# Order of the expert-row dot products, their weights and the scheduled jobs within each slot of the late stage, on VectorE and ScalarE

A Trainium2 kernel in raw Bass, reviewed for correctness before it was run.

## The reference

~~~python
import jax, jax.numpy as jnp
from jax import lax
import numpy as np
D_MODEL = 1024
BATCH = 1
SEQ = 1024
DEPTH = 1
PLE_DIM = 256
BLOCK = 128
EPS = 1e-6
ROPE_THETA = 10000.0
RET_HEADS = 4
RET_DK = 128
RET_DV = 128
RET_QKW = RET_HEADS * RET_DK
RET_VW = RET_HEADS * RET_DV
SGU_GROUPS = 4
SGU_GROUP_CH = 128
SGU_WIDTH = SGU_GROUPS * SGU_GROUP_CH
ATT_HEADS = 8
ATT_KV_HEADS = 2
ATT_DH = 64
ATT_GROUP = ATT_HEADS // ATT_KV_HEADS
ATT_QW = ATT_HEADS * ATT_DH
ATT_KVW = ATT_KV_HEADS * ATT_DH
WINDOW = 128
NEG_INF = -1e30
PEER_HEADS = 8
PEER_KEYS = 128
PEER_EXPERTS = PEER_KEYS * PEER_KEYS
PEER_QDIM = 256
PEER_TOPK = 16
IN_WIDTHS = (RET_QKW, RET_QKW, RET_VW, RET_VW,
             SGU_WIDTH, SGU_WIDTH,
             ATT_QW, ATT_KVW, ATT_KVW,
             D_MODEL, D_MODEL, D_MODEL)
D_IN = sum(IN_WIDTHS)
kernel_name = 'hybrid_retention_sgu_swa_peer_encoder'
def rms_norm(x, g):
    xf = x.astype(jnp.float32)
    y = xf * lax.rsqrt(jnp.mean(xf * xf, axis=-1, keepdims=True) + EPS)
    return (y * g.astype(jnp.float32)).astype(x.dtype)
def rope_tables(seq, dim):
    inv = 1.0 / (ROPE_THETA ** (jnp.arange(0, dim, 2, dtype=jnp.float32) / dim))
    ang = jnp.arange(seq, dtype=jnp.float32)[:, None] * inv[None, :]
    return jnp.cos(ang), jnp.sin(ang)
def apply_rope(x, cos, sin):
    x1, x2 = jnp.split(x.astype(jnp.float32), 2, axis=-1)
    c = cos[None, :, None, :]
    s = sin[None, :, None, :]
    return jnp.concatenate([x1 * c - x2 * s, x2 * c + x1 * s], axis=-1).astype(x.dtype)
def split_columns(z):
    offs = [int(o) for o in np.cumsum(IN_WIDTHS)[:-1]]
    return jnp.split(z, offs, axis=-1)
def retention_chunkwise(q, k, v, log_gamma, strict):
    B, H, S, dk = q.shape
    dv = v.shape[-1]
    C = BLOCK
    N = S // C
    qc = q.reshape(B, H, N, C, dk)
    kc = k.reshape(B, H, N, C, dk)
    vc = v.reshape(B, H, N, C, dv)
    idx = jnp.arange(C, dtype=jnp.float32)
    diff = idx[:, None] - idx[None, :]
    mask = (diff > 0) if strict else (diff >= 0)
    lg = log_gamma[:, None, None]
    decay = jnp.where(mask[None], jnp.exp(lg * jnp.maximum(diff, 0.0)[None]), 0.0)
    scores = jnp.einsum('bhncd,bhnjd->bhncj', qc, kc) * decay[None, :, None]
    out_inner = jnp.einsum('bhncj,bhnje->bhnce', scores, vc)
    k_w = jnp.exp(log_gamma[:, None] * (C - 1 - idx)[None, :])
    kv = jnp.einsum('bhncd,hc,bhnce->bhnde', kc, k_w, vc)
    chunk_decay = jnp.exp(log_gamma * C)[None, :, None, None]
    def step(state, kv_n):
        return state * chunk_decay + kv_n, state
    _, prev = lax.scan(step, jnp.zeros((B, H, dk, dv), jnp.float32), jnp.moveaxis(kv, 2, 0))
    prev = jnp.moveaxis(prev, 0, 2)
    q_w = jnp.exp(log_gamma[:, None] * (idx + 1.0)[None, :])
    out_cross = jnp.einsum('bhncd,hc,bhnde->bhnce', qc, q_w, prev)
    return (out_inner + out_cross).reshape(B, H, S, dv)
def retention_branch(q, k, v, g, decay_logit, gn_gain, cos, sin):
    B, S, _ = q.shape
    q = apply_rope(q.reshape(B, S, RET_HEADS, RET_DK), cos, sin)
    k = apply_rope(k.reshape(B, S, RET_HEADS, RET_DK), cos, sin)
    v = v.reshape(B, S, RET_HEADS, RET_DV)
    qh = jnp.transpose(q, (0, 2, 1, 3)).astype(jnp.float32)
    kh = jnp.transpose(k, (0, 2, 1, 3)).astype(jnp.float32) * (RET_DK ** -0.5)
    vh = jnp.transpose(v, (0, 2, 1, 3)).astype(jnp.float32)
    log_g = jax.nn.log_sigmoid(decay_logit.astype(jnp.float32))
    fwd = retention_chunkwise(qh, kh, vh, log_g[0], strict=False)
    bwd = retention_chunkwise(qh[:, :, ::-1], kh[:, :, ::-1], vh[:, :, ::-1], log_g[1], strict=True)[:, :, ::-1]
    y = jnp.transpose(fwd + bwd, (0, 2, 1, 3))
    y = y * lax.rsqrt(jnp.mean(y * y, axis=-1, keepdims=True) + EPS)
    y = (y * gn_gain.astype(jnp.float32).reshape(RET_HEADS, RET_DV)).reshape(B, S, RET_VW)
    return (jax.nn.silu(g.astype(jnp.float32)) * y).astype(q.dtype)
def sgu_branch(u, v, ln_g, ln_b, w_s, b_s):
    B, S, _ = u.shape
    N = S // BLOCK
    uf = jax.nn.gelu(u.astype(jnp.float32), approximate=False)
    vf = jax.nn.gelu(v.astype(jnp.float32), approximate=False)
    mu = jnp.mean(vf, axis=-1, keepdims=True)
    var = jnp.mean(jnp.square(vf - mu), axis=-1, keepdims=True)
    vf = (vf - mu) * lax.rsqrt(var + EPS) * ln_g.astype(jnp.float32) + ln_b.astype(jnp.float32)
    vf = vf.reshape(B, N, BLOCK, SGU_GROUPS, SGU_GROUP_CH)
    mixed = jnp.einsum('gij,bnjgc->bnigc', w_s.astype(jnp.float32), vf)
    mixed = mixed + jnp.transpose(b_s.astype(jnp.float32))[None, None, :, :, None]
    return (uf * mixed.reshape(B, S, SGU_WIDTH)).astype(u.dtype)
def window_attention(q, k, v, q_gain, k_gain, sink, cos, sin):
    B, S, _ = q.shape
    N = S // BLOCK
    q = apply_rope(rms_norm(q.reshape(B, S, ATT_HEADS, ATT_DH), q_gain), cos, sin)
    k = apply_rope(rms_norm(k.reshape(B, S, ATT_KV_HEADS, ATT_DH), k_gain), cos, sin)
    v = v.reshape(B, S, ATT_KV_HEADS, ATT_DH)
    pad = ((0, 0), (BLOCK, BLOCK), (0, 0), (0, 0))
    kp = jnp.pad(k, pad).reshape(B, N + 2, BLOCK, ATT_KV_HEADS, ATT_DH)
    vp = jnp.pad(v, pad).reshape(B, N + 2, BLOCK, ATT_KV_HEADS, ATT_DH)
    kb = jnp.concatenate([kp[:, :-2], kp[:, 1:-1], kp[:, 2:]], axis=2)
    vb = jnp.concatenate([vp[:, :-2], vp[:, 1:-1], vp[:, 2:]], axis=2)
    qb = q.reshape(B, N, BLOCK, ATT_KV_HEADS, ATT_GROUP, ATT_DH)
    s = jnp.einsum('bnikgd,bnjkd->bnkgij', qb.astype(jnp.float32), kb.astype(jnp.float32)) * (ATT_DH ** -0.5)
    qpos = jnp.arange(BLOCK)[:, None] + BLOCK
    kpos = jnp.arange(3 * BLOCK)[None, :]
    abs_k = jnp.arange(N)[:, None, None] * BLOCK - BLOCK + kpos[None]
    valid = (jnp.abs(qpos - kpos)[None] <= WINDOW) & (abs_k >= 0) & (abs_k < S)
    s = jnp.where(valid[None, :, None, None], s, NEG_INF)
    sk = sink.astype(jnp.float32).reshape(ATT_KV_HEADS, ATT_GROUP)[None, None, :, :, None, None]
    m = jnp.maximum(jnp.max(s, axis=-1, keepdims=True), sk)
    e = jnp.exp(s - m)
    prob = e / (jnp.sum(e, axis=-1, keepdims=True) + jnp.exp(sk - m))
    o = jnp.einsum('bnkgij,bnjkd->bnikgd', prob, vb.astype(jnp.float32))
    return o.reshape(B, S, ATT_QW).astype(q.dtype)
def peer_ffn(xn, wq, sub_keys, u_tab, v_tab):
    B, S, D = xn.shape
    xb = xn.reshape(-1, BLOCK, D)
    kf = sub_keys.astype(jnp.float32)
    def block(xt):
        T = xt.shape[0]
        q = (xt @ wq).astype(jnp.float32).reshape(T, PEER_HEADS, 2, PEER_QDIM // 2)
        s = jnp.einsum('thpc,hpkc->thpk', q, kf)
        s1, i1 = lax.top_k(s[:, :, 0], PEER_TOPK)
        s2, i2 = lax.top_k(s[:, :, 1], PEER_TOPK)
        cand_s = (s1[..., :, None] + s2[..., None, :]).reshape(T, PEER_HEADS, PEER_TOPK * PEER_TOPK)
        cand_e = (i1[..., :, None] * PEER_KEYS + i2[..., None, :]).reshape(T, PEER_HEADS, PEER_TOPK * PEER_TOPK)
        top_s, sel = lax.top_k(cand_s, PEER_TOPK)
        eid = jnp.take_along_axis(cand_e, sel, axis=-1)
        gate = jax.nn.softmax(top_s, axis=-1)
        act = jax.nn.gelu(jnp.einsum('thkd,td->thk', u_tab[eid], xt).astype(jnp.float32), approximate=False)
        w = (gate * act).astype(xt.dtype)
        return jnp.einsum('thk,thkd->td', w, v_tab[eid])
    return lax.map(block, xb).reshape(B, S, D)
def setup_inputs(seed: int = 0) -> dict:
    key = jax.random.key(seed)
    ks = jax.random.split(key, 26)
    nrm = lambda k, shp, sc: jax.random.normal(k, shp, jnp.float32) * sc
    gain = lambda k, shp: 1.0 + 0.05 * jax.random.normal(k, shp, jnp.float32)
    base_decay = jnp.log(2.0 ** (5.0 + jnp.arange(RET_HEADS, dtype=jnp.float32)) - 1.0)
    return {
        'x': nrm(ks[0], (BATCH, SEQ, D_MODEL), 1.0),
        'p': nrm(ks[1], (DEPTH, BATCH, SEQ, PLE_DIM), 1.0),
        'norm_mix': gain(ks[2], (DEPTH, D_MODEL)),
        'w_in': nrm(ks[3], (DEPTH, D_MODEL, D_IN), D_MODEL ** -0.5),
        'ret_decay': base_decay[None, None, :] + nrm(ks[4], (DEPTH, 2, RET_HEADS), 0.1),
        'ret_norm': gain(ks[5], (DEPTH, RET_VW)),
        'sgu_ln_g': gain(ks[6], (DEPTH, SGU_WIDTH)),
        'sgu_ln_b': nrm(ks[7], (DEPTH, SGU_WIDTH), 0.05),
        'sgu_w': nrm(ks[8], (DEPTH, SGU_GROUPS, BLOCK, BLOCK), BLOCK ** -0.5),
        'sgu_b': 1.0 + nrm(ks[9], (DEPTH, SGU_GROUPS, BLOCK), 0.1),
        'att_q_norm': gain(ks[10], (DEPTH, ATT_DH)),
        'att_k_norm': gain(ks[11], (DEPTH, ATT_DH)),
        'att_sink': nrm(ks[12], (DEPTH, ATT_HEADS), 0.5),
        'w_proj_ret': nrm(ks[13], (DEPTH, RET_VW, D_MODEL), RET_VW ** -0.5),
        'w_proj_sgu': nrm(ks[14], (DEPTH, SGU_WIDTH, D_MODEL), SGU_WIDTH ** -0.5),
        'w_proj_att': nrm(ks[15], (DEPTH, ATT_QW, D_MODEL), ATT_QW ** -0.5),
        'w_out': nrm(ks[16], (DEPTH, D_MODEL, D_MODEL), D_MODEL ** -0.5),
        'norm_ffn': gain(ks[17], (DEPTH, D_MODEL)),
        'peer_wq': nrm(ks[18], (DEPTH, D_MODEL, PEER_HEADS * PEER_QDIM), D_MODEL ** -0.5),
        'peer_keys': nrm(ks[19], (DEPTH, PEER_HEADS, 2, PEER_KEYS, PEER_QDIM // 2), (PEER_QDIM // 2) ** -0.5),
        'peer_u': nrm(ks[20], (DEPTH, PEER_EXPERTS, D_MODEL), D_MODEL ** -0.5),
        'peer_v': nrm(ks[21], (DEPTH, PEER_EXPERTS, D_MODEL), PEER_HEADS ** -0.5),
        'norm_ple': gain(ks[22], (DEPTH, D_MODEL)),
        'ple_gate': nrm(ks[23], (DEPTH, D_MODEL, D_MODEL), D_MODEL ** -0.5),
        'ple_proj': nrm(ks[24], (DEPTH, PLE_DIM, D_MODEL), PLE_DIM ** -0.5),
    }
def reference(x, p, norm_mix, w_in, ret_decay, ret_norm, sgu_ln_g, sgu_ln_b, sgu_w, sgu_b,
              att_q_norm, att_k_norm, att_sink, w_proj_ret, w_proj_sgu, w_proj_att, w_out,
              norm_ffn, peer_wq, peer_keys, peer_u, peer_v, norm_ple, ple_gate, ple_proj):
    S = x.shape[1]
    cos_r, sin_r = rope_tables(S, RET_DK)
    cos_a, sin_a = rope_tables(S, ATT_DH)
    h = x
    for i in range(DEPTH):
        xn = rms_norm(h, norm_mix[i])
        (q_r, k_r, v_r, g_r, u_s, v_s, q_a, k_a, v_a,
         gate_r, gate_s, gate_a) = split_columns(xn @ w_in[i])
        y_r = retention_branch(q_r, k_r, v_r, g_r, ret_decay[i], ret_norm[i], cos_r, sin_r)
        y_s = sgu_branch(u_s, v_s, sgu_ln_g[i], sgu_ln_b[i], sgu_w[i], sgu_b[i])
        y_a = window_attention(q_a, k_a, v_a, att_q_norm[i], att_k_norm[i], att_sink[i], cos_a, sin_a)
        merged = (jax.nn.sigmoid(gate_r) * (y_r @ w_proj_ret[i])
                  + jax.nn.sigmoid(gate_s) * (y_s @ w_proj_sgu[i])
                  + jax.nn.sigmoid(gate_a) * (y_a @ w_proj_att[i]))
        h = h + merged @ w_out[i]
        h = h + peer_ffn(rms_norm(h, norm_ffn[i]), peer_wq[i], peer_keys[i], peer_u[i], peer_v[i])
        h = h + jax.nn.sigmoid(rms_norm(h, norm_ple[i]) @ ple_gate[i]) * (p[i] @ ple_proj[i])
    return h
_drawn_inputs = setup_inputs
def setup_inputs(seed=0):
    import zlib
    import numpy as np
    out = dict(_drawn_inputs(seed))
    spreads = {}
    factors = {'att_q_norm': 6.827, 'att_k_norm': 6.717, 'att_sink': 8.0, 'norm_ple': 6.931}
    for name, (base, spread) in spreads.items():
        noise = np.random.default_rng([zlib.crc32(name.encode()), seed]).standard_normal(out[name].shape)
        drawn = base * np.exp(spread * noise) if base else spread * noise
        out[name] = __import__('jax').numpy.asarray(drawn.astype(out[name].dtype))
    for name, factor in factors.items():
        out[name] = (out[name] * factor).astype(out[name].dtype)
    return out
~~~

## The kernel before

This version passed the check below.

Parts that the change does not touch are left out, as marked.

~~~python
from contextlib import ExitStack
import numpy as np
import concourse.bass as bass
from concourse import mybir
from concourse.alu_op_type import AluOpType as ALU
F32 = mybir.dt.float32
BF16 = mybir.dt.bfloat16
U32 = mybir.dt.uint32
ACT = mybir.ActivationFunctionType
AX = mybir.AxisListType
P = 128
S, D = 1024, 1024
T = S // P
DC = D // P
assert DC == T
EPS = 1e-6
RH, RD = 4, 128
RW = RH * RD
G, GC = 4, 128
AH, AKV, AD = 8, 2, 64
AW, AKW = AH * AD, AKV * AD
WIN = 3 * P
NEG = -1e30
PH, PK, PC, TOPK = 8, 128, 128, 16
NSEL = PH * TOPK
CAND = TOPK * TOPK
PLE = 256
HB = 512
KEPT = 3
NR = 4 * (RD // 2)
NA = 2 * (AD // 2)
FIRST = 1
SLOTS = 12
SCRATCH = 8192
class Semaphores:
    def __init__(self):
        self.taken = []
    def new(self, nc, name):
        self.taken.append((name, nc.alloc_semaphore(name)))
        return self.taken[-1][1]
    def prime(self, nc):
        for name, semaphore in self.taken:
            if not name.rstrip("0123456789").endswith(("_in", "_step")):
                nc.gpsimd.sem_inc(semaphore, FIRST)
        nc.all_engine_barrier()
# ... lines 46 to 84 left out
class Decays:
    def __init__(self, A, R, sem, sb):
        K = 2 * RH
# ... lines 88 to 100 left out
    def scalar_part(self, act):
        Z = self.Z
# ... lines 103 to 135 left out
def keys_stage(nc, A, R, X):
    NW = 2 * RW + 2 * AKW
    with ExitStack() as ctx:
        sem = lambda n: R["semaphores"].new(nc, "k_" + n)
        sb = lambda n, s: ctx.enter_context(nc.sbuf_tensor("k_" + n, s, F32))
        pb = lambda n, s: ctx.enter_context(nc.psum_tensor("k_" + n, s, F32))
# ... lines 142 to 155 left out
        Z = {n: sem(n) for n in ("rms_ready square_ready xs_ready xt_done xnt_ready k_done v_done a_done v_ready va_ready k_ready kt_done "
# ... lines 157 to 334 left out
def branches_stage(nc, A, R, X):
    Q_A, Q_R, G_R = (n * HB for n in range(KEPT))
    with ExitStack() as ctx:
        sem = lambda n: R["semaphores"].new(nc, "b_" + n)
        sb = lambda n, s: ctx.enter_context(nc.sbuf_tensor("b_" + n, s, F32))
        pb = lambda n: ctx.enter_context(nc.psum_tensor("b_" + n, [P, HB], F32))
# ... lines 341 to 361 left out
        Z = {n: sem(n) for n in names}
# ... lines 363 to 403 left out
        def _(pe):
# ... lines 405 to 438 left out
            def tile(t, before):
# ... lines 440 to 483 left out
                for out, done, left, right in ((p5, "inner_done", st, lambda hs: v[:, hs]), (p6, "cross_b_done", qt, lambda hs: R["state_b"][:, t + 1, hs]),
                                               (p7, "cross_f_done", qt, lambda hs: R["state_f"][:, t, hs])):
                    if out is p6:
                        pe.wait_ge(Z["states_ready"], 1 + FIRST)
                    if out is p7:
                        pe.wait_ge(Z["ya_t_ready"], t + FIRST)
                    for h in range(RH):
# ... lines 491 to 634 left out
GROUPS = ((0, 1), (2, 3, 4), (5, 6, 7))
PAIRS = T * NSEL // 2
HEAD_PAIRS = TOPK // 2
RING = 4
CHUNK = 2048
UNITS = 6
DIAGS = 3
TENSOR_ROWS = 2 * ((1, 3, 5, 7),) + 3 * ((1, 3, 5, 6, 7),) + 3 * ((1, 2, 3, 5, 6, 7),)
ACCS = 3
SPARE = len(GROUPS[0])
PLE_TILES = ((0, 1), (2, 3, 4, 5, 6, 7))
PROLOGUE_US = 6.5
OPENING = ((("xt", 0, 0), 0), (("query", 0, 0), 1), (("xt", 0, 1), 1), (("qturn", 0, 0), 2), (("score", 0, 0), 3), (("query", 0, 1), 4), (("query", 0, 2), 5))
# ... lines 648 to 655 left out
class Plan:
# ... lines 657 to 673 left out
    def count(self):
# ... lines 675 to 684 left out
        for job in self.jobs:
            if job.head is not None and job.head < job.slot:
                self.tails[job.slot].append(job)
                self.heads[job.head].append((job, True))
            else:
                self.heads[job.slot].append((job, False))
    def take(self, source, *indices):
        first = len(self.chunks)
        self.chunks += [(source, n) for n in indices]
        return first
    def group(self, g):
        tiles = GROUPS[g]
        k = len(tiles)
        for kind, first in (("vs", 0), ("us", 2)):
            c = self.take("w_late", first, first + 1)
            for i in range(k):
                self.add((g, i), kind, 6.9, pa=1, chunk=c, n_chunks=2, g=g, i=i)
# ... lines 702 to 763 left out
    def place(self):
        slot, used = 0, 0.0
        jobs = iter([job for job in self.jobs if job.t is None])
        for job in jobs:
            if used >= PROLOGUE_US:
# ... lines 769 to 775 left out
        for key, after in OPENING:
            self.of[key].slot = slot + after
        self.first = slot + 6
        rest = [job for job in jobs if job.slot is None]
        us, at = 0.0, float(self.first)
        of_group = [sum(job.us for job in rest if job.g == g) for g in range(len(GROUPS))]
        rate = [PROLOGUE_US] + [0.0] * (len(GROUPS) - 1)
        begin = self.first + of_group[0] / PROLOGUE_US
        for g in range(1, len(GROUPS)):
            end = self.first + GROUPS[g][0] * NSEL // 2 - 2 * HEAD_PAIRS - 8
            rate[g] = of_group[g] / (end - begin)
            begin = self.first + len(PLE_TILES[0]) * NSEL // 2 + 8
        for job in rest:
            if job.g == 2:
# ... lines 790 to 796 left out
            else:
                job.slot = int(at)
                at += job.us / rate[job.g]
        self.end = self.first + PAIRS
        self.n_slots = self.end + 12
        self.place_ple()
# ... lines 803 to 810 left out
    def place_ple(self):
        free = 0
        for t in range(T):
            queries = [job.slot for job in self.jobs if job.kind == "query" and job.g <= (t not in PLE_TILES[0]) + 1]
            slot = max(self.first + (t + 1) * NSEL // 2, max(queries) + 12, free)
            self.of["hturn", t].slot = slot + 1
            for half in range(2):
# ... lines 818 to 821 left out
    def searches(self):
# ... lines 823 to 829 left out
        for q in range(2):
            for part, after in enumerate((-2, -2, -2, -1)):
                put(self.first + after + q, q, part)
        for q in range(2, T * PH):
            for part, after in enumerate((3, 4, 5, 7)):
                put(self.first + (q - 2) * HEAD_PAIRS + after, q, part)
def late_stage(nc, A, R, X):
    plan = Plan()
    with ExitStack() as ctx:
        sem = lambda n: R["semaphores"].new(nc, "l_" + n)
        sb = lambda n, s, d=F32: ctx.enter_context(nc.sbuf_tensor("l_" + n, s, d))
        psum = lambda n, s: ctx.enter_context(nc.psum_tensor("l_" + n, s, F32))
# ... lines 842 to 880 left out
        chunk = lambda n: R["ring"][:, n % RING, :] if n % RING < 2 else ring_rest[:, n % RING - 2, :]
        wide_chunk = lambda first, c: chunk(first + c // 4).rearrange("p (c n) -> p c n", c=4)[:, c % 4, :]
        number = lambda g, i: sum(len(group) for group in GROUPS[:g]) + i
        last = GROUPS[-1]
        sum_of = lambda t: merged[:, last.index(t), :] if t in last else acc[:, t % ACCS, :]
        xn_of = lambda t: xt[:, last.index(t), :] if t in last else xn[:, t % 2, :]
        turned = lambda g, i: (ht, o, gain)[i][:] if GROUPS[g] is last else xt[:, i, :]
        summed = lambda g, i: merged[:, i, :] if g else acc[:, i, :]
        scaled = lambda g, i: xt[:, i, :] if g else xn[:, i, :]
        nth = lambda g, i: sum(len(group) > i for group in GROUPS[:g + 1])
        n_dve = lambda r: sum(not on_tensor(n) for n in range(r))
        n_pe = lambda r: r - n_dve(r)
        ring_in = [sem(f"ring{n}_in") for n in range(RING)]
# ... lines 894 to 922 left out
        def loaded(eng, n):
            wait(eng, ring_in[n % RING], (n // RING + (n % RING >= 2)) * 16)
        def pair_of(s):
            g = s - plan.first
            return g if 0 <= g < PAIRS else None
        @block.sync
        def _(sp):
# ... lines 930 to 1017 left out
            for s in range(plan.n_slots):
# ... lines 1019 to 1032 left out
                for t in range(K0, last[0]):
                    g = [n for n, group in enumerate(GROUPS) if t in group][0]
                    stored = plan.of["out", g, 1, GROUPS[g].index(t)].slot + 5
                    if s == max(stored, plan.first - 1 if t < 2 else plan.first + (t - 1) * NSEL // 2 + 1):
                        load_xn(t)
                    given = plan.of["pgate", t - ACCS, 1].slot + 4 if t >= ACCS else 0
                    if s == max(stored, plan.first - 1 if t < 2 else plan.first + (t - 1) * NSEL // 2 + 9, given):
                        load_h(t)
                for n in chunks_at[s]:
# ... lines 1042 to 1073 left out
        def _(pe):
# ... lines 1075 to 1180 left out
            def weigh(r):
                first, last = n_pe(r) == n_pe(r // NSEL * NSEL), n_pe(r) + 1 == n_pe((r // NSEL + 1) * NSEL)
                pe.wait_ge(diag_ready, n_pe(r) + 1)
                if first:
                    wait(pe, h2_ready, r // NSEL)
                for half in range(2):
                    hs = slice(half * HB, (half + 1) * HB)
                    ins = pe.matmul(acc2[:, hs], diag[n_pe(r) % DIAGS][:], rows[:, r % SLOTS, D + half * HB:D + (half + 1) * HB], start=first, stop=last)
                ins.then_inc(acc2_done, 1)
            query_of = {job.y: job for job in plan.jobs if job.kind == "query"}
# ... lines 1191 to 1194 left out
            for s in range(plan.n_slots):
                g = pair_of(s - 1)
                if g is not None:
                    for r in (2 * g, 2 * g + 1):
                        if on_tensor(r):
# ... lines 1200 to 1202 left out
                for job, partly in plan.heads[s]:
                    if job.n_chunks == 2:
                        programs[job.kind](job, not partly)
                    else:
                        programs[job.kind](job)
        @block.scalar
        def _(act):
# ... lines 1210 to 1249 left out
            def keep_normed(job):
                g, i = job.g, job.i
                if GROUPS[g] is not last:
                    wait(act, xn_out[i], (nth(g, i) - (i < K0)) * 16)
                for half in range(2):
                    n = job.pb[half]
                    act.wait_ge(pb_done, n + 1)
                    if half == 0:
                        act.wait_ge(pb_done, job.pb[1] + 1)
                    act.copy(turned(g, i)[:, half * HB:(half + 1) * HB], pb[n % 4][:]).then_inc(pb_free[n % 4], 1)
            def keep_query(job):
                n = job.pa[0]
                act.wait_ge(pa_done, n + 1)
                if job.y > 1:
                    act.wait_ge(pb_done, qturn_of[job.y - 2].pb[0] + 1)
                act.copy(q_of(job.y), pa[n % 2][:]).then_inc(pa_free[n % 2], 1)
            def keep_turned(job):
                n = job.pb[0]
                act.wait_ge(pb_done, n + 1)
                act.copy(qt_of(job.y), pb[n % 4][:]).then_inc(pb_free[n % 4], 1)
            def keep_scores(job):
                n, y = job.pb[0], job.y
                act.wait_ge(pb_done, n + 1)
                if y == 0:
                    act.copy(s_in[:].rearrange("p q a b -> p (q a b)"), pb[n % 4][:]).then_inc(pb_free[n % 4], 1)
                    return
                scores_stored(act, y - 2)
                act.copy(so_of(y), pb[n % 4][:]).then_inc(pb_free[n % 4], 1)
                freed_pb(act, n)
                act.dma_start(X["s"][GROUPS[job.g][job.i]][:, job.j * HB:(job.j + 1) * HB], so_of(y)).then_inc(s_out[y % 2], 16)
            def norm_sum(job):
                t = job.t
                act.wait_ge(h2_ready, t + 1)
                wait(act, out_ready, 2 * t)
                wait(act, prms_ready, t)
                act.activation(o[:], sum_of(t), ACT.Square, accum_out=prms[:, 0:1]).then_inc(prms_done, 1)
                act.wait_ge(prms_done, t + 1)
                wait(act, prstd_ready, t)
                act.activation(prms[:, 1:2], prms[:, 0:1], ACT.Sqrt, scale=1.0 / D, bias=R["eps"][:]).then_inc(prms_ready, 1)
            def keep_sum(job):
                for half in range(2):
                    n = job.pb[half]
                    act.wait_ge(pb_done, n + 1)
                    for c in range(4):
                        col = half * 4 + c
                        ins = act.mul(ht[:, col * P:(col + 1) * P], pb[n % 4][:, c * P:(c + 1) * P], R["col_ple"][:, col:col + 1])
                    ins.then_inc(pb_free[n % 4], 1)
                norm_sum(job)
            def sigmoid_sum(job):
                n = job.pa[0]
                act.wait_ge(prstd_ready, job.t + 1)
                act.wait_ge(pa_done, n + 1)
                wait(act, out_ready, 2 * (job.t - 1) + job.half + 1)
                act.activation(o[:, job.half * HB:(job.half + 1) * HB], pa[n % 2][:], ACT.Sigmoid, scale=prms[:, 2:3]).then_inc(pa_free[n % 2], 1)
            def convert(q):
                act.wait_ge(parts_ready, q + 1)
                act.copy(part_f[:], part_u[:])
                act.mul(top_f[:, 0, :], top_at[:, 0, :], float(PK))
                act.copy(top_f[:, 1, :], top_at[:, 1, :]).then_inc(converted, 1)
            def exponentials(q):
                act.wait_ge(best_ready, q + 1)
                act.mul(total[:, q % 2, 0:1], best[:, q % 2, 0:1], -1.0).then_inc(neg_ready, 1)
                act.wait_ge(neg_ready, q + 1)
                act.activation(soft[:, q % 2, :], best[:, q % 2, :], ACT.Exp, bias=total[:, q % 2, 0:1], scale=1.0, accum_out=total[:, q % 2, 1:2]).then_inc(exp_ready, 1)
                act.wait_ge(exp_ready, q + 1)
            def share(q):
                act.wait_ge(sum_ready, q + 1)
                act.mul(gates[:, q % 3, :], soft[:, q % 2, :], total[:, q % 2, 2:3]).then_inc(gate_ready, 1)
                act.wait_ge(gate_ready, q + 1)
            def weights(g):
                c, k = divmod(g, HEAD_PAIRS)
                n = 2 * k
                act.wait_ge(dot_done, 2 * g + 2)
                act.activation(dots[:, n:n + 2], dots[:, n:n + 2], ACT.Gelu).then_inc(act_done, 1)
                act.wait_ge(act_done, g + 1)
                for r in (2 * g, 2 * g + 1) if on_tensor(2 * g) else (2 * g + 1, 2 * g):
                    m = r % TOPK
                    ins = act.mul(wts[:, m:m + 1], dots[:, m:m + 1], gates[:, c % 3, m:m + 1])
                    if on_tensor(r):
                        order(ins)
                        wait(act, acc2_done, n_pe(r) - DIAGS + 1)
                        act.mul(diag[n_pe(r) % DIAGS][:], R["ident"][:], wts[:, m:m + 1]).then_inc(diag_ready, 1)
                    else:
                        ins.then_inc(wts_ready, 1)
            qturn_of = {job.y: job for job in plan.jobs if job.kind == "qturn"}
            programs = {"vs": gelu_gated, "us": gelu_gated, "yst": keep_gated, "gate": sigmoid_gate, "turn": keep_merged, "xt": keep_normed, "query": keep_query, "qturn": keep_turned, "score": keep_scores,
                        "hturn": keep_sum, "pgate": sigmoid_sum}
            norms_at, deviations_at = ([[] for _ in range(plan.n_slots)] for _ in range(2))
            for g, group in enumerate(GROUPS):
                for i in range(len(group)):
                    deviations_at[plan.of["vs", g, i].slot + 2].append((g, i))
                    norms_at[plan.of["out", g, 1, i].slot + (2 if g else 2 + i)].append((g, i))
            for s in range(plan.n_slots):
                if s % 8 == 0:
                    order.turn()
                for job in plan.at[s - 1] if s else ():
                    if job.kind in programs:
                        programs[job.kind](job)
                for g, i in deviations_at[s]:
                    deviation(g, i)
                for g, i in norms_at[s]:
                    norm(g, i)
                for q, part in plan.parts[s - 1] if s else ():
                    if part == 2:
                        convert(q)
                        exponentials(q)
                    if part == 3:
                        share(q)
                if pair_of(s) is not None:
                    weights(pair_of(s))
            for i in range(K):
                act.wait_ge(h_out[i], (nth(len(GROUPS) - 2, i) - (i < K0)) * 16)
        @block.vector
        def _(dve):
            order = Order(dve, dve_step)
            tt = dve.tensor_tensor
            grid = lambda ap: ap.rearrange("p (a b) -> p a b", a=TOPK)
            square, hots = [P, TOPK, TOPK], [P, TOPK, 2, TOPK]
            def evacuate(n, ins):
                ins.then_inc(pb_free[n % 4], 1)
                freed_pb(dve, n)
            def variance(job):
                i = job.i
                freed_pa(dve, job.pa[0])
                dve.bn_stats(bn[:], vg(i)).then_inc(bn_step, 1)
                dve.wait_ge(bn_step, number(job.g, i) + 1)
                dve.bn_aggr(mv[:, i, 0:2], bn[:]).then_inc(var_ready, 1)
                dve.wait_ge(var_ready, number(job.g, i) + 1)
            def normalise(g, i):
                k = number(g, i)
                dve.wait_ge(std_ready, k + 1)
                order(dve.reciprocal(mv[:, i, 3:4], mv[:, i, 2:3]))
                order(dve.tensor_scalar(vg(i), vg(i), mv[:, i, 0:1], mv[:, i, 3:4], ALU.subtract, ALU.mult))
                dve.wait_ge(ln_in, (g + 1) * 32)
                order(tt(vg(i), vg(i), ln_g, ALU.mult))
                tt(vg(i), vg(i), ln_b, ALU.add).then_inc(vn_ready, 1)
                dve.wait_ge(vn_ready, k + 1)
            def gated(job):
                n, i = job.pb[0], job.i
                by_group = lambda ap: ap.rearrange("p (g n) -> p g n", g=G)
                dve.wait_ge(pb_done, n + 1)
                dve.wait_ge(b_mix_in, 16)
                evacuate(n, tt(by_group(vg(i)), by_group(pb[n % 4][:]), wide(b_mix[:], GC), ALU.add))
                freed_pa(dve, plan.of["us", job.g, i].pa[0])
                tt(ug(i), ug(i), vg(i), ALU.mult).then_inc(ys_ready, 1)
                dve.wait_ge(ys_ready, number(job.g, i) + 1)
            def merge(job):
                br, half = divmod(job.n, 2)
                m = merged[:, job.i, half * HB:(half + 1) * HB]
                n = job.pb[0]
                freed_pa(dve, plan.of["gate", job.g, job.n, job.i].pa[0])
                dve.wait_ge(pb_done, n + 1)
                if br == 0:
                    wait(dve, h_out[job.i], (nth(job.g, job.i) - 1 - (job.i < K0)) * 16)
                    evacuate(n, tt(m, pb[n % 4][:], sg(job.i), ALU.mult))
                else:
                    evacuate(n, tt(part_sum, pb[n % 4][:], sg(job.i), ALU.mult))
                    ins = tt(m, m, part_sum, ALU.add)
                    if job.n == UNITS - 1:
                        ins.then_inc(merged_done, 1)
                        dve.wait_ge(merged_done, sum(len(group) for group in GROUPS[:job.g]) + job.i + 1)
                    else:
                        order(ins)
            def add_input(job):
                n = job.pb[0]
                dve.wait_ge(pb_done, n + 1)
                dve.wait_ge(x_in[job.i], nth(job.g, job.i) * 16)
                hs = slice(job.half * HB, (job.half + 1) * HB)
                evacuate(n, tt(summed(job.g, job.i)[:, hs], pb[n % 4][:], merged[:, job.i, hs], ALU.add))
            def scale(g, i):
                k = sum(len(group) for group in GROUPS[:g]) + i
                dve.wait_ge(rms_ready, k + 1)
                order(dve.reciprocal(rms[:, 2:3], rms[:, 1:2]))
                dve.wait_ge(gain_in, 16)
                dve.scalar_tensor_tensor(out=scaled(g, i), in0=summed(g, i), scalar=rms[:, 2:3], in1=gain[:], op0=ALU.mult, op1=ALU.mult).then_inc(xs_ready, 1)
                dve.wait_ge(xs_ready, k + 1)
            def reciprocal_rms(job):
                dve.wait_ge(prms_ready, job.t + 1)
                if job.t:
                    freed_pa(dve, plan.of["pgate", job.t - 1, 1].pa[0])
                dve.reciprocal(prms[:, 2:3], prms[:, 1:2]).then_inc(prstd_ready, 1)
                dve.wait_ge(prstd_ready, job.t + 1)
            def output(t, half):
                hs, n = slice(half * HB, (half + 1) * HB), plan.of["pproj", t, half].pb[0]
                freed_pa(dve, plan.of["pgate", t, half].pa[0])
                dve.wait_ge(pb_done, n + 1)
                evacuate(n, tt(o[:, hs], o[:, hs], pb[n % 4][:], ALU.mult))
                tt(sum_of(t)[:, hs], sum_of(t)[:, hs], o[:, hs], ALU.add).then_inc(out_ready, 1)
                dve.wait_ge(out_ready, 2 * t + half + 1)
            def top16(scores, values, where):
                for k in range(2):
                    eight = slice(8 * k, 8 * k + 8)
                    order(dve.max(values[:, eight], scores))
                    order(dve.max_index(where[:, eight], values[:, eight], scores))
                    if k == 0:
                        order(dve.match_replace(out=scores, in_to_replace=values[:, eight], in_values=scores, imm_value=-3e38))
            def search_keys(q, half):
                if q < 2:
                    freed_pb(dve, plan.of["score", 0, 0].pb[0])
                else:
                    dve.wait_ge(scores_in[q % 2], q // 2 * 16)
                wait(dve, converted, q)
                top16(s_in[:, q % 2, half, :], top[:, half, :], top_at[:, half, :])
            def search_pairs(q):
                tt(grid(cand[:]), top[:, 0, :].unsqueeze(2).to_broadcast(square), top[:, 1, :].unsqueeze(1).to_broadcast(square), ALU.add).then_inc(searched, 1)
                dve.wait_ge(searched, q + 1)
                wait(dve, gate_ready, q - 1)
                top16(cand[:], best[:, q % 2, :], best_at[:])
                dve.tensor_scalar(part_u[:, 0, :], best_at[:], 4, None, ALU.logical_shift_right).then_inc(best_ready, 1)
                dve.wait_ge(best_ready, q + 1)
                dve.tensor_scalar(part_u[:, 1, :], best_at[:], 15, None, ALU.bitwise_and).then_inc(parts_ready, 1)
                dve.wait_ge(parts_ready, q + 1)
            def choose(q):
                dve.wait_ge(converted, q + 1)
                wait(dve, at_ready, q - 2)
                order(tt(hot[:], part_f[:].rearrange("p k a -> p a k").unsqueeze(3).to_broadcast(hots),
                         R["iota16"][:].unsqueeze(1).unsqueeze(1).to_broadcast(hots), ALU.is_equal))
                order(tt(hot[:], hot[:], top_f[:].unsqueeze(1).to_broadcast(hots), ALU.mult))
                ins = dve.tensor_reduce(expert[:, q % 3, :], hot[:].rearrange("p a k b -> p a (k b)"), AX.X, ALU.add)
                ins.then_inc(chosen, 1)
                dve.wait_ge(chosen, q + 1)
                dve.wait_ge(exp_ready, q + 1)
                dve.reciprocal(total[:, q % 2, 2:3], total[:, q % 2, 1:2]).then_inc(sum_ready, 1)
                dve.wait_ge(sum_ready, q + 1)
            def dot(r):
                t, n = r // NSEL, r % TOPK
                if r % NSEL == 0 and K0 <= t < last[0]:
                    dve.wait_ge(xn_in[t % 2], t // 2 * 16)
                dve.wait_ge(row_in[r % SLOTS], (r // SLOTS + 1) * 16)
                u = rows[:, r % SLOTS, 0:D]
                dve.scalar_tensor_tensor(out=u, in0=u, scalar=1.0, in1=xn_of(t), op0=ALU.mult, op1=ALU.mult,
                                         accum_out=dots[:, n:n + 1]).then_inc(dot_done, 1)
            def weigh(r):
                t, n = r // NSEL, r % TOPK
                dve.wait_ge(wts_ready, n_dve(r) + 1)
                wait(dve, acc_done, n_dve(r))
                if r % NSEL == 0 and K0 <= t < last[0]:
                    dve.wait_ge(acc_in[t % ACCS], (t // ACCS + (t % ACCS >= K0)) * 16)
                dve.scalar_tensor_tensor(out=sum_of(t), in0=rows[:, r % SLOTS, D:2 * D], scalar=wts[:, n:n + 1], in1=sum_of(t),
                                         op0=ALU.mult, op1=ALU.add).then_inc(acc_done, 1)
            def finish(t):
                dve.wait_ge(acc_done, n_dve((t + 1) * NSEL))
                dve.wait_ge(acc2_done, n_pe((t + 1) * NSEL))
                tt(sum_of(t), sum_of(t), acc2[:], ALU.add).then_inc(h2_ready, 1)
                dve.wait_ge(h2_ready, t + 1)
            programs = {"vs": variance, "mix": gated, "proj": merge, "out": add_input, "hturn": reciprocal_rms}
            scales_at, normed_at = ([[] for _ in range(plan.n_slots)] for _ in range(2))
            for g, group in enumerate(GROUPS):
                for i in range(len(group)):
                    normed_at[plan.of["vs", g, i].slot + 3].append((g, i))
                    scales_at[plan.of["out", g, 1, i].slot + (3 if g else 2 + 2 * i)].append((g, i))
            for s in range(plan.n_slots):
                order.turn()
                if pair_of(s) is not None:
                    dot(2 * pair_of(s))
                    dot(2 * pair_of(s) + 1)
                for g, i in scales_at[s]:
                    scale(g, i)
                for g, i in normed_at[s]:
                    normalise(g, i)
                for job in plan.at[s - 1] if s else ():
                    if job.kind in programs:
                        programs[job.kind](job)
                g = pair_of(s - 1)
                if g is not None:
                    for r in (2 * g, 2 * g + 1):
                        if not on_tensor(r):
                            weigh(r)
                if g is not None and (2 * g + 2) % NSEL == 0:
                    finish(2 * g // NSEL)
                for t in range(T):
                    for half in range(2):
                        if s == plan.of["pgate", t, half].slot + 2:
                            output(t, half)
                for q, part in plan.parts[s]:
                    if part < 2:
                        search_keys(q, part)
                    else:
                        (search_pairs, choose)[part - 2](q)
SPILLS = {"xnt": [T, P, DC * P], "v": [T, P, RW], "kt": [T, P, RW], "yt": [T, P, 2 * RW], "h": [T, P, D], "xn": [T, P, D],
          "s": [T, P, 2 * PH * PK]}
def build_program(nc, A, X=None):
    if X is None:
        X = {n: nc.dram_tensor(f"kept_{n}", s, F32).ap() for n, s in SPILLS.items()}
    with ExitStack() as ctx:
        R = {"semaphores": Semaphores()}
        for n, s, d in (("ident", [P, P], F32), ("eps", [P, 1], F32), ("col_ple", [P, DC], F32), ("iota16", [P, TOPK], F32)):
            R[n] = ctx.enter_context(nc.sbuf_tensor("all_" + n, s, d))
        R["ring"] = ctx.enter_context(nc.sbuf_tensor("all_ring", [P, 2, CHUNK], F32))
        R["xt"] = ctx.enter_context(nc.sbuf_tensor("all_xt", [P, max(len(group) for group in GROUPS), D], F32))
        with ExitStack() as mixers:
            for n, s in (("col_mix", [P, DC]), ("col_ret", [P, RH]), ("sink", [P, AH]), ("decays", [P, 40]), ("decay_mask", [P, RH, P]), ("state_f", [P, T + 1, RW]), ("state_b", [P, T + 1, RW]), ("ka_t", [P, T + 2, P]), ("va", [P, T + 2, AKW]),
                         ("w_branches", [P, DC, KEPT * HB])):
                R[n] = mixers.enter_context(nc.sbuf_tensor("mix_" + n, s, F32))
            keys_stage(nc, A, R, X)
            R["semaphores"].clear(nc)
            branches_stage(nc, A, R, X)
            R["semaphores"].clear(nc)
        late_stage(nc, A, R, X)
def constants():
    def rotary(dim):
        inv = (np.float32(1.0) / (np.float32(10000.0) ** (np.arange(0, dim, 2, dtype=np.float32) / np.float32(dim)))).astype(np.float32)
        ang = np.arange(S, dtype=np.float32)[:, None] * inv[None, :]
        return np.cos(ang).astype(np.float32), np.sin(ang).astype(np.float32)
    (cr, sr), (ca, sa) = rotary(RD), rotary(AD)
    scale = np.float32(RD ** -0.5)
    table = np.concatenate([cr, sr, cr * scale, sr * scale, ca, sa], axis=1).reshape(T, P, NR + NA)
    pos = np.arange(P)
    key = np.arange(WIN)
    near = np.abs(pos[:, None] + P - key[None, :]) <= P
    mask = np.empty((T, P, WIN), np.float32)
    for t in range(T):
        there = (t * P - P + key >= 0) & (t * P - P + key < S)
        mask[t] = np.where(near & there[None, :], 0.0, NEG)
    j, c = pos[:, None], pos[None, :]
    distance = np.stack([np.maximum(c - j, 0), np.maximum(j - c, 0)], axis=1).astype(np.float32)
    exponents = np.stack([P - 1 - pos, pos, pos + 1, P - pos], axis=1).astype(np.float32)
    return {"rotary": table, "window_mask": mask, "distance": distance, "exponent_col": exponents, "ident": np.eye(P, dtype=np.float32),
            "iota16": np.tile(np.arange(TOPK, dtype=np.float32), (P, 1))}
def layout(x, p, norm_mix, w_in, ret_decay, ret_norm, sgu_ln_g, sgu_ln_b, sgu_w, sgu_b, att_q_norm, att_k_norm, att_sink, w_proj_ret, w_proj_sgu,
           w_proj_att, w_out, norm_ffn, peer_wq, peer_keys, peer_u, peer_v, norm_ple, ple_gate, ple_proj):
    c = np.ascontiguousarray
    chunks = lambda w: c(np.asarray(w).reshape(-1, P, w.shape[-1]).transpose(1, 0, 2))
    col = lambda v: c(np.asarray(v).reshape(-1, P).T)
    w = np.asarray(w_in[0])
    offs = np.cumsum([0, RW, RW, RW, RW, G * GC, G * GC, AW, AKW, AKW, D, D, D])
    q_r, k_r, v_r, g_r, u_s, v_s, q_a, k_a, v_a, g0, g1, g2 = (w[:, offs[n]:offs[n + 1]] for n in range(12))
    heads = [n // 2 + (AH // AKV) * (n % 2) for n in range(AH)]
    by_head = [slice(n * AD, (n + 1) * AD) for n in heads]
    q_a = np.concatenate([q_a[:, s] for s in by_head], axis=1)
    wpa = np.concatenate([np.asarray(w_proj_att[0])[s] for s in by_head], axis=0)
    def quarters(w):
        w = np.asarray(w).reshape(-1, 4, P, HB).transpose(0, 2, 1, 3)
        return [part.reshape(P, CHUNK) for part in w]
    late = quarters(v_s) + quarters(u_s)
    for n in range(UNITS):
        br, half = divmod(n, 2)
        cols = slice(half * HB, (half + 1) * HB)
        late += quarters((g0, g1, g2)[br][:, cols])
        late += quarters((np.asarray(w_proj_ret[0]), np.asarray(w_proj_sgu[0]), wpa)[br][:, cols])
    for w_square in (np.asarray(w_out[0]), np.asarray(peer_wq[0]), np.asarray(ple_gate[0])):
        for column in range(0, w_square.shape[1], HB):
            late += quarters(w_square[:, column:column + HB])
    arrays = {
        "x": c(np.asarray(x[0]).reshape(T, P, D)),
        "p_t": c(np.asarray(p[0, 0]).reshape(T, P, 2, P).transpose(0, 3, 2, 1)),
        "w_keys": chunks(np.concatenate([k_r, v_r, k_a, v_a], axis=1)),
        "w_branches_kept": c(np.concatenate([q_a, q_r, g_r], axis=1).reshape(DC, P, KEPT * HB)),
        "w_late": np.stack(late),
        "ple_proj": chunks(ple_proj[0]),
        "peer_keys_t": c(np.asarray(peer_keys[0]).reshape(2 * PH, PK, PC).transpose(2, 0, 1)),
        "peer_uv": np.concatenate([peer_u[0], peer_v[0]], axis=1),
        "norm_mix_col": col(norm_mix[0]), "ret_norm_col": col(ret_norm[0]), "norm_ple_col": col(norm_ple[0]), "norm_ffn": np.asarray(norm_ffn[0]),
        "ret_decay": np.asarray(ret_decay[0]).reshape(2 * RH), "att_sink": np.asarray(att_sink[0])[heads],
# ... lines 1604 to 1608 left out
def kernel(**inputs):
# ... lines 1610 to 1613 left out
    A = {n: nc.dram_tensor(f"in_{n}", a.shape, mybir.dt.from_np(a.dtype), kind="ExternalInput").ap() for n, a in arrays.items()}
    A["out"] = nc.dram_tensor("out", (T, P, D), F32, kind="ExternalOutput").ap()
# ... lines 1616 to 1619 left out
~~~

## The change

The change rearranges the work inside one slot of the late stage. ScalarE computes the GELU and gate weights of the current pair of expert rows at the head of the slot, before the slot's evacuations, so that the weights reach VectorE and TensorE sooner. VectorE first finishes the scheduled jobs of the slot, then runs the two dot products directly ahead of the weighted sums. The first pair keeps its weights at the end of its slot, because the first head's gates are produced in that slot.

~~~diff
--- before.py
+++ after.py
@@ -1338,11 +1338,16 @@
             for g, group in enumerate(GROUPS):
                 for i in range(len(group)):
                     deviations_at[plan.of["vs", g, i].slot + 2].append((g, i))
                     norms_at[plan.of["out", g, 1, i].slot + (2 if g else 2 + i)].append((g, i))
+            def weights_of(s):
+                if pair_of(s) is not None:
+                    weights(pair_of(s))
             for s in range(plan.n_slots):
                 if s % 8 == 0:
                     order.turn()
+                if s > plan.first:
+                    weights_of(s)
                 for job in plan.at[s - 1] if s else ():
                     if job.kind in programs:
                         programs[job.kind](job)
                 for g, i in deviations_at[s]:
@@ -1354,10 +1359,10 @@
                         convert(q)
                         exponentials(q)
                     if part == 3:
                         share(q)
-                if pair_of(s) is not None:
-                    weights(pair_of(s))
+                if s == plan.first:
+                    weights_of(s)
             for i in range(K):
                 act.wait_ge(h_out[i], (nth(len(GROUPS) - 2, i) - (i < K0)) * 16)
         @block.vector
         def _(dve):
@@ -1499,18 +1504,18 @@
                     normed_at[plan.of["vs", g, i].slot + 3].append((g, i))
                     scales_at[plan.of["out", g, 1, i].slot + (3 if g else 2 + 2 * i)].append((g, i))
             for s in range(plan.n_slots):
                 order.turn()
-                if pair_of(s) is not None:
-                    dot(2 * pair_of(s))
-                    dot(2 * pair_of(s) + 1)
                 for g, i in scales_at[s]:
                     scale(g, i)
                 for g, i in normed_at[s]:
                     normalise(g, i)
                 for job in plan.at[s - 1] if s else ():
                     if job.kind in programs:
                         programs[job.kind](job)
+                if pair_of(s) is not None:
+                    dot(2 * pair_of(s))
+                    dot(2 * pair_of(s) + 1)
                 g = pair_of(s - 1)
                 if g is not None:
                     for r in (2 * g, 2 * g + 1):
                         if not on_tensor(r):
~~~

## The check

The check is the build for the chip, then a run in the instruction-level simulator with its race detector on. The run must end, and the outputs must be finite and agree with the reference within bounds. The ways it can end:

A. it passes
B. a data race: two accesses to the same memory (SBUF, PSUM or DRAM) that nothing orders, a PSUM bank conflict among them
C. a semaphore race: a wait that different increments can meet, or an increment or clear that is not ordered with a wait and can change what the wait sees
D. deadlock or hang: instructions wait on each other for ever, whether the build finds the cycle, the simulator stops, or the run times out
E. NaN or inf turns up in an output or on the way
F. wrong values: finite, but they differ from the reference by more than the check allows
G. a read of memory that was never written or still holds another tile's data, or an access out of bounds
H. the build refuses the kernel: no space, an operand or instruction that the hardware rules do not allow, or a check of the builder such as low-precision accumulation
I. the chip stops the program with an error

## The review, before the run

**Slot order.** Both engines still use the same pair for slot `s`, namely `pair_of(s) = s - plan.first`.
- VectorE in slot `s` now runs `scale`, `normalise`, the jobs of `plan.at[s - 1]`, `dot(2g)` and `dot(2g+1)`, then `weigh`.
- ScalarE in slot `s > plan.first` now runs `weights(g)`, the jobs of `plan.at[s - 1]`, then deviations, norms and search parts.

Each stream runs in order, so a wait at the front holds everything behind it.

**Place of least trust: jobs that both engines handle in the same slot.** `weights(g)` opens with `act.wait_ge(dot_done, 2 * g + 2)`. The last two of those increments come from VectorE's `dot` calls of the same slot, now behind its jobs. Some of those jobs wait for ScalarE's half of the same job, which is now behind `weights(g)`.

- `hturn`, from visible lines only: `reciprocal_rms` does `dve.wait_ge(prms_ready, job.t + 1)`. The increment is the Sqrt in `norm_sum`, called from `keep_sum`, ScalarE's program for the same `hturn` job. Both run at `s = hturn.slot + 1`.
  - For t=0 the slot is at least `first + 64 + 1`, so `s` is at least `first + 66` and g is at least 66.
  - With g=66, ScalarE waits for `dot_done >= 134`. VectorE has given 132 and stands at `prms_ready >= 1`. `norm_sum` lies behind ScalarE's wait. Neither moves.
- `vs`: `variance` does `freed_pa(dve, job.pa[0])` before reading `vg(i)`. That bank is freed by `gelu_gated`, ScalarE's program for the same job in the same slot.
  - Group 0's `vs` jobs precede `plan.first`, where `pair_of` is None.
  - Group 1's rate is reckoned over the slots from `begin = first + of_group[0] / PROLOGUE_US` up to `first + 104`, so its jobs should fall among live pairs. Its first `vs` job should close the cycle even before the first `hturn`.

The old order had no such cycle. VectorE issued the dots first, and ScalarE ran its jobs before waiting for them. Either move alone would keep one side free; together they reverse both sides.

**Does anything else release it?** Only `dot` increments `dot_done` in the code shown. Slot `plan.first` is excepted on ScalarE alone, which covers one pair. TensorE cannot help: the missing increments belong to ScalarE and VectorE.

**Checked and found safe**
- Gates: `share(q)` for q>=1 runs at `first + 8(q-1) + 1` or earlier, and head q's weights start at `first + 8q`. For q=0, `share(0)` is in slot `first`, and the exception keeps `weights(0)` after it.
- Reuse of `gates[:, q % 3]`: the last reader, head q-3, ends before slot `first + 8(q-2)`, ahead of `share(q)`.
- `dots` and `wts` repeat every 16 rows, eight slots. `dot_done`, `wts_ready` and `acc_done` still order those uses.
- `diag`: `wait(act, acc2_done, n_pe(r) - DIAGS + 1)` is unchanged, and TensorE weighs pair `s - 1` in slot `s`.
- `deviation` (`vs.slot + 2`) and `normalise` (`vs.slot + 3`) use results of earlier slots. For groups 1 and 2, `norm` and `scale` sit at `out.slot + 2` and `+ 3`, also safe.
- `order.turn()` still opens the slot on both engines, ahead of the moved ScalarE `order(ins)`.
- Shapes, dtypes, PSUM banks, allocations and arithmetic are untouched, so the build has nothing new to refuse. No wait was removed, so a new race before the stop is unlikely.

Chances: A 3%, B 1%, C 1%, D 93%, E 0.5%, F 0.5%, G 0.5%, H 0.3%, I 0.2%.

Forecast: D

## The result

The version deadlocked.

~~~text
DeadlockException: Deadlock detected!
simulate(): machine quiescent with 41 timeline(s) still parked — deadlock:
  core 0 I-11492: parked on SemWait { wait: SyncWait { sync_type: semaphore, id: 184, ant_name: Some("l_dot_done"), wait_mode: sem_ge_imm, wait_value: Some(28), wait_reg: None }, receive_overhead_ns: 8 }
  core 0 I-11494: parked on DeviceAcquire { device: Engine { engine: Activation, component: WAIT_STAGE }, role: OTHER, parts: DeviceParts { mask: 65535, mode: 0 } }
  core 0 I-11496: parked on DeviceAcquire { device: Engine { engine: Activation, component: WAIT_STAGE }, role: OTHER, parts: DeviceParts { mask: 65535, mode: 0 } }
  core 0 I-17976: parked on SemWait { wait: SyncWait { sync_type: semaphore, id: 158, ant_name: Some("l_pa0_free"), wait_mode: sem_ge_imm, wait_value: Some(13), wait_reg: None }, receive_overhead_ns: 7 }
  core 0 I-17978: parked on DeviceAcquire { device: Engine { engine: DVE, component: WAIT_STAGE }, role: OTHER, parts: DeviceParts { mask: 65535, mode: 0 } }
  core 0 I-17980: parked on DeviceAcquire { device: Engine { engine: DVE, component: WAIT_STAGE }, role: OTHER, parts: DeviceParts { mask: 65535, mode: 0 } }
  core 0 I-1927: parked on SemWait { wait: SyncWait { sync_type: semaphore, id: 174, ant_name: Some("l_searched"), wait_mode: sem_ge_imm, wait_value: Some(4), wait_reg: None }, receive_overhead_ns: 0 }
  core 0 I-2505: parked on SemWait { wait: SyncWait { sync_type: semaphore, id: 188, ant_name: Some("l_acc_done"), wait_mode: sem_ge_imm, wait_value: Some(13), wait_reg: None }, receive_overhead_ns: 8 }
  core 0 I-7258: parked on DeviceAcquire { device: Engine { engine: PE, component: WAIT_STAGE }, role: OTHER, parts: DeviceParts { mask: 65535, mode: 0 } }
  core 0 I-7258: parked on SemWait { wait: SyncWait { sync_type: semaphore, id: 187, ant_name: Some("l_diag_ready"), wait_mode: sem_ge_imm, wait_value: Some(14), wait_reg: None }, receive_overhead_ns: 29 }
  core 0 I-7259: parked on DeviceAcquire { device: Engine { engine: PE, component: WAIT_STAGE }, role: OTHER, parts: DeviceParts { mask: 65535, mode: 0 } }
  core 0 I-7260: parked on DeviceAcquire { device: Engine { engine: PE, component: WAIT_STAGE }, role: OTHER, parts: DeviceParts { mask: 65535, mode: 0 } }
  core 0 I-7261: parked on DeviceAcquire { device: Engine { engine: PE, component: WAIT_STAGE }, role: OTHER, parts: DeviceParts { mask: 65535, mode: 0 } }
  core 0 I-7262: parked on DeviceAcquire { device: Engine { engine: PE, component: WAIT_STAGE }, role: OTHER, parts: DeviceParts { mask: 65535, mode: 0 } }
[cut]
~~~

## The repair

A later version passed the same check. Against the failing version:

~~~diff
--- before.py
+++ after.py
@@ -1499,28 +1499,28 @@
                 dve.wait_ge(h2_ready, t + 1)
             programs = {"vs": variance, "mix": gated, "proj": merge, "out": add_input, "hturn": reciprocal_rms}
             scales_at, normed_at = ([[] for _ in range(plan.n_slots)] for _ in range(2))
             for g, group in enumerate(GROUPS):
                 for i in range(len(group)):
                     normed_at[plan.of["vs", g, i].slot + 3].append((g, i))
                     scales_at[plan.of["out", g, 1, i].slot + (3 if g else 2 + 2 * i)].append((g, i))
             for s in range(plan.n_slots):
                 order.turn()
+                if pair_of(s) is not None:
+                    dot(2 * pair_of(s))
+                    dot(2 * pair_of(s) + 1)
                 for g, i in scales_at[s]:
                     scale(g, i)
                 for g, i in normed_at[s]:
                     normalise(g, i)
                 for job in plan.at[s - 1] if s else ():
                     if job.kind in programs:
                         programs[job.kind](job)
-                if pair_of(s) is not None:
-                    dot(2 * pair_of(s))
-                    dot(2 * pair_of(s) + 1)
                 g = pair_of(s - 1)
                 if g is not None:
                     for r in (2 * g, 2 * g + 1):
                         if not on_tensor(r):
                             weigh(r)
                 if g is not None and (2 * g + 2) % NSEL == 0:
                     finish(2 * g // NSEL)
                 for t in range(T):
                     for half in range(2):
~~~

## Which parts matter

Each of these was run through the same check:

- only the part of the repair at lines 1508 to 1508 (from `for g, i in scales_at[s]:`) of the failing version: read memory that it had not written, or went out of bounds ("RuntimeError: Attempt to read data for sbuf tensor l_dots (id: 102) accessed memory that's uninitialized")
- only the part of the repair at lines 1515 to 1517 (from `if pair_of(s) is not None:`) of the failing version: deadlocked, as before

## Why

**Code order in one live slot.** Write `g = pair_of(s)`.
- ScalarE, for `s > plan.first`: `weights_of(s)`, then the programs of `plan.at[s - 1]`, then the rest.
- VectorE: `scale`, `normalise`, the programs of `plan.at[s - 1]`, then `dot(2g)` and `dot(2g+1)`, then `weigh`, outputs and searches.

`weights(g)` opens with `act.wait_ge(dot_done, 2 * g + 2)`. Its last two increments come from the dots at the back of VectorE's slot. A VectorE job that opens with `freed_pa` waits for ScalarE to evacuate a PSUM bank. When ScalarE does that in the same slot, the evacuation stands behind `weights(g)`. Each stream's front then waits for the other's back.

**Against the dump.** ScalarE is parked on `l_dot_done` at 28, so `2 * g + 2` gives g=13 and slot `first + 13`. It has passed `weights(12)`, which needed 26, so VectorE has finished the dots of slot `first + 12`.

VectorE is parked on `l_pa0_free` at 13. After the dots of slot `first + 12` nothing in that slot waits on a `pa` bank, because `output` does so only much later. VectorE therefore stands among its jobs of slot `first + 13`, before `dot(26)` and `dot(27)`. `dot_done` is at 26, and the missing free lies behind ScalarE's wait.

The other waits fit. `l_diag_ready` at 14 is TensorE's `n_pe(r) + 1`, fed by ScalarE's `weights`. `l_acc_done` and `l_searched` are raised by VectorE code behind the stuck job.

**The job.** `hturn` cannot occur this early, since its slot is at least `first + 65`. A `vs` job of group 1 fits best: `variance` starts with `freed_pa(dve, job.pa[0])`, and ScalarE's `gelu_gated` serves the same job in the same slot. The dump names no job, and `gelu_gated`, `freed_pa` and the bank numbering are left out, so this stays likely but unproven.

**The repair.** It moves the two dots back ahead of `scale`, `normalise` and the jobs on VectorE. ScalarE's early `weights_of(s)` stays. The dots of slot `s` then stand ahead of that slot's VectorE jobs and no longer wait for ScalarE's evacuations in the same slot. `weights(g)` completes, ScalarE evacuates, and VectorE's jobs proceed. No wait is weakened, so this is a cure and not a silenced check.

The repair is one move made of two edits, and both are needed.
- Only the insertion at the front: the dots run twice and `dot_done` rises by four a slot. By the code, slot `first` alone brings it to 4, which is what `weights(1)` asks for, so ScalarE can read `dots[:, 2:4]` before they are written. That fits the reported uninitialised read of `l_dots`; the message names neither column nor slot. The second call would also multiply `u` again, since `out=u, in0=u`.
- Only the deletion at the back: no dot is left, so `dot_done` never rises. That run deadlocked for want of any producer, and says nothing more about the original cycle.

ScalarE's reordering and its exception for `plan.first` are in the passing version, so they are not a fault on their own. The VectorE move with ScalarE in its old order was not run.

## On a chip

The same hang should occur on the chip: the two semaphore waits are in the program, and the PSUM page of the Trainium skill describes the ScalarE and VectorE queues as strict FIFO, so neither engine can step past its wait. The Debugging Trainium Hangs page of the Trainium skill lists an unsatisfiable set of semaphore waits as a usual cause of a kernel-level hang. No run on a chip is shown.

## The review in hindsight

The forecast and the mechanism were right. The deciding step was to place both halves of a shared job beside the two moved blocks: "The last two of those increments come from VectorE's `dot` calls of the same slot, now behind its jobs", while ScalarE's half of the job is "now behind `weights(g)`".

The worked numbers were for `hturn` at g=66, the case provable from visible lines, but the run stopped at g=13. The review did say that group 1's first `vs` job should close the cycle earlier, and the `l_pa0_free` wait agrees with that. It could not give the slot, because most of the job durations are left out.

One of its safe lines is loose. "`order.turn()` still opens the slot on both engines" is true of VectorE only; ScalarE calls it under `if s % 8 == 0:`. Nothing in the result turned on it.

"Either move alone would keep one side free" is confirmed for the ScalarE move by the repaired version. For the VectorE move it was not run.

## What to carry to other kernels

When work is reordered on two in-order engines that feed each other within one loop trip, write both new orders side by side and check that waits at the front of one do not need increments at the back of the other in both directions at once. Include waits hidden in helpers that free a bank, and test the trips where both engines serve the same job. Moving a producer later while its consumer moves earlier is the pair to suspect: here the consumer's move passed once the producer was back in front.
